# A change to a kernel

A Trainium2 kernel in Tile for eight cores. Each change is traced through the code before it is run; then its result is given, and at the end why.

## The inputs

From the reference program:

~~~python
D_MODEL = 1024
BATCH = 1
SEQ = 512
DEPTH = 1
CHUNK = 64
HEAD_DIM = 64
A_HEADS = 8
A_LEFT_CHUNKS = 8
A_BAND = (A_LEFT_CHUNKS + 1) * CHUNK
A_MAX_REL = 128
B_Q_HEADS = 8
B_KV_HEADS = 2
B_GROUP = B_Q_HEADS // B_KV_HEADS
B_WINDOW = 128
B_BAND_CHUNKS = B_WINDOW // CHUNK
B_BAND = B_BAND_CHUNKS * CHUNK
D_A = A_HEADS * HEAD_DIM
D_BQ = B_Q_HEADS * HEAD_DIM
D_BKV = B_KV_HEADS * HEAD_DIM
N_BRANCH = 2
D_IN = 3 * D_A + D_BQ + 2 * D_BKV + N_BRANCH * D_MODEL
D_FF = ((8 * D_MODEL // 3 + 255) // 256) * 256
ROPE_THETA = 10000.0
RMS_EPS = 1e-6
FFN_RES = 0.5
NEG_INF = -1e30
kernel_name = "hybrid_chunked_relbias_swa_sink_macaron"
_drawn_inputs = setup_float32
def setup_float32(seed: int = 0) -> dict:
    key = jax.random.key(0)
    ks = jax.random.split(key, 16)
    f32 = jnp.float32
    def w(k, shape, fan_in):
        return jax.random.normal(k, shape, f32) * (fan_in ** -0.5)
    def gain(k):
        return 1.0 + 0.02 * jax.random.normal(k, (DEPTH, D_MODEL), f32)
    return {
        "x": jax.random.normal(ks[0], (BATCH, SEQ, D_MODEL), f32),
        "g_ffn1": gain(ks[1]),
        "w_ffn1_gu": w(ks[2], (DEPTH, D_MODEL, 2 * D_FF), D_MODEL),
        "w_ffn1_down": w(ks[3], (DEPTH, D_FF, D_MODEL), D_FF),
        "g_mix": gain(ks[4]),
        "w_in": w(ks[5], (DEPTH, D_MODEL, D_IN), D_MODEL),
        "a_rel_bias": 0.5 * jax.random.normal(ks[6], (DEPTH, A_HEADS, 2 * A_MAX_REL + 1), f32),
        "b_sinks": jax.random.normal(ks[7], (DEPTH, B_Q_HEADS), f32),
        "w_branch_a": w(ks[8], (DEPTH, D_A, D_MODEL), D_A),
        "w_branch_b": w(ks[9], (DEPTH, D_BQ, D_MODEL), D_BQ),
        "w_out": w(ks[10], (DEPTH, D_MODEL, D_MODEL), D_MODEL),
        "g_ffn2": gain(ks[11]),
        "w_ffn2_gu": w(ks[12], (DEPTH, D_MODEL, 2 * D_FF), D_MODEL),
        "w_ffn2_down": w(ks[13], (DEPTH, D_FF, D_MODEL), D_FF),
        "g_final": 1.0 + 0.02 * jax.random.normal(ks[14], (D_MODEL,), f32),
    }
def setup_float32(seed=0):
    import zlib
    import numpy as np
    out = dict(_drawn_inputs(seed))
    spreads = {}
    factors = {'g_ffn1': 6.101, 'g_mix': 8.0, 'b_sinks': 8.0, 'g_ffn2': 7.181, 'g_final': 2.873}
    for name, (base, spread) in spreads.items():
        noise = np.random.default_rng([zlib.crc32(name.encode()), seed]).standard_normal(out[name].shape)
        drawn = base * np.exp(spread * noise) if base else spread * noise
        out[name] = __import__('jax').numpy.asarray(drawn.astype(out[name].dtype))
    for name, factor in factors.items():
        out[name] = (out[name] * factor).astype(out[name].dtype)
    return out
def setup_inputs():
    return {k: jnp.asarray(v).astype(jnp.bfloat16) for k, v in setup_float32(0).items()}
~~~

## The kernel

This version passes the check below.

~~~python
import numpy as np
import concourse.bass as bass
import concourse.tile as tile
from concourse import mybir
BF = mybir.dt.bfloat16
F16 = mybir.dt.float16
F32 = mybir.dt.float32
I32 = mybir.dt.int32
AF = mybir.ActivationFunctionType
AL = mybir.AluOpType
GROUPS = [list(range(8))]
CORES = ("core_a", "core_b", "hbm")
D, S, HB = 1024, 512, 256
FF, FC = 2816, 352
NEG = -1e30
RSQRT_MAGIC = 1597463007.0
PS_SCALE = 1.0 / 16.0
def input_shard_spec():
    return {
        "w_ffn1_down": (None, CORES, None),
        "w_ffn2_down": (None, CORES, None),
        "a_rel_bias": (None, CORES, None),
        "b_sinks": (None, CORES),
        "w_branch_a": (None, None, CORES),
        "w_branch_b": (None, None, CORES),
        "w_out": (None, CORES, None),
    }
TP, TC, TS, TE = 0, 64, 64 + 512, 64 + 1024
def _tables():
    t = np.zeros((128, TE + 32), np.float32)
    for i in range(32):
        t[64 + i + 32, TP + i] = -1.0
        t[64 + i, TP + i + 32] = 1.0
    inv = 10000.0 ** (-np.arange(32, dtype=np.float32) / 32)
    ang = np.arange(512, dtype=np.float32)[None, :] * inv[:, None].astype(np.float32)
    t[64:96, TC:TC + 512] = np.cos(ang)
    t[96:128, TC:TC + 512] = np.cos(ang)
    t[64:96, TS:TS + 512] = np.sin(ang)
    t[96:128, TS:TS + 512] = np.sin(ang)
    for p in range(128):
        t[p, TE + p % 32] = 1.0
    return t.astype(np.float16)
def kernel(tc, ins, outs):
    nc = tc.nc
    out = outs[0]
    x = ins["x"]
    tab_d = nc.inline_tensor(_tables(), name="const_tables")
    with (
        tc.sbuf_pool(name="cst", bufs=1) as cst,
        tc.sbuf_pool(name="big", bufs=1) as big,
        tc.sbuf_pool(name="wk", bufs=2) as wk,
        tc.psum_pool(name="ps", bufs=8) as ps,
        tc.tile_pool(name="dr", bufs=1, space=bass.MemoryType.DRAM) as dr,
    ):
        pid = nc.sync.partition_id()
        def bank(shape=(128, 512), dt=F32):
            return ps.tile(list(shape), dt, name="bk", tag="bk")
        P2 = range(2)
        a2a_src = [[[big.tile([128, 8, 4, 32], F16, name=f"as{s}{h}{p}") for p in P2] for h in P2] for s in range(3)]
        a2a_dst = [[[big.tile([128, 8, 128], F16, name=f"ad{s}{h}{p}") for p in P2] for h in P2] for s in range(3)]
        ag_src = [[[cst.tile([128, 4, 32], F16, name=f"gs{s}{h}{p}") for p in P2] for h in P2] for s in range(2)]
        ag_dst = [[[big.tile([128, 8, 128], F16, name=f"gd{s}{h}{p}") for p in P2] for h in P2] for s in range(2)]
        r_src = [[cst.tile([128, 32], F32, name=f"rs{s}{h}") for h in P2] for s in range(2)]
        r_dst = [[big.tile([128, 8, 32], F32, name=f"rd{s}{h}") for h in P2] for s in range(2)]
        o_src = [cst.tile([128, 256], F16, name=f"os{h}") for h in P2]
        o_dst = [big.tile([128, 8, 256], F16, name=f"od{h}") for h in P2]
        y_src = [cst.tile([128, 256], BF, name=f"ys{h}") for h in P2]
        y_dst = [big.tile([128, 8, 256], BF, name=f"yd{h}") for h in P2]
        shared = [t[:] for g in (a2a_dst + ag_dst) for l in g for t in l] + [t[:] for g in (r_dst + [o_dst, y_dst]) for t in g]
        with tc.collective(replica_groups=GROUPS, shared_outs=shared, sems=30) as cc, tc.manual_schedule():
            sem_i = [0]
            def exch(dst, src, **kw):
                sem = cc.sems[sem_i[0]]
                sem_i[0] += 1
                inc = cc.remote_dma_broadcast_einops(dst, src, remote_sem=sem, **kw)
                cc.wait_inc(sem, inc, acquire=[dst])
            nc.scalar.preload_act_table(AF.Silu)
            gl1 = cst.tile([8, 128], BF, name="gl1")
            gl = cst.tile([24, 128], BF, name="gl")
            sinkb = cst.tile([128, 1], BF, name="sinkb")
            x_sb = [big.tile([128, D], BF, name=f"x{t}") for t in range(4)]
            xr = x[0].rearrange("(t p) d -> p t d", p=128)
            nc.scalar.dma_start(out=gl1[:], in_=ins["g_ffn1"][0].rearrange("(k p) -> k p", p=128))
            nc.scalar.dma_start(out=x_sb[0][:], in_=xr[:, 0, :])
            nc.scalar.dma_start(out=x_sb[1][:], in_=xr[:, 1, :])
            def hold(dma, inst):
                tc.add_manual_dep(dma.ins, inst.ins.name, mybir.DependencyInfo(mybir.DependencyClass.Sync, mybir.DependencyReason.DATA), reason="pace")
            class GU:
                def __init__(self, w, tiles):
                    self.v = w[0].rearrange("(k p) (e f) -> p k e f", p=128, e=2)
                    self.t = tiles
                def load(self, c, after=None):
                    for e in P2:
                        d = nc.sync.dma_start(out=self.t[c][:, :, e, :], in_=self.v[:, 2 * c:2 * c + 2, e, bass.ds(pid * FC, FC)])
                        if after is not None:
                            hold(d, after)
                def w(self, k, e, j, n):
                    return self.t[k // 2][:, k % 2, e, j * 128:j * 128 + n]
            wdn_t = big.tile([128, 3, D], BF, name="wdn")
            def load_dn(w, after=None):
                wt = wdn_t
                for d in (
                    nc.sync.dma_start(out=wt[:, 0:2, :], in_=w[0, 0:256, :].rearrange("(k p) n -> p k n", p=128)),
                    nc.sync.dma_start(out=wt[0:96, 2, :], in_=w[0, 256:352, :]),
                ):
                    if after is not None:
                        hold(d, after)
                return wt
            wgu_t = [big.tile([128, 2, 2, FC], BF, name=f"wgu{c}") for c in range(4)]
            w1 = GU(ins["w_ffn1_gu"], wgu_t)
            w2 = GU(ins["w_ffn2_gu"], wgu_t)
            w1.load(0)
            w1.load(1)
            w1.load(2)
            w1.load(3)
            for t in (2, 3):
                nc.sync.dma_start(out=x_sb[t][:], in_=xr[:, t, :])
            wd1 = load_dn(ins["w_ffn1_down"])
            xo = cst.tile([64, D], BF, name="xo")
            xv = x[0].rearrange("(h r i) d -> h r i d", h=2, r=8)
            for h in P2:
                nc.sync.dma_start(out=xo[h * 32:(h + 1) * 32, :], in_=xv[h, bass.ds(pid, 1), :, :])
            for i, nm in enumerate(("g_mix", "g_ffn2")):
                nc.sync.dma_start(out=gl[i * 8:(i + 1) * 8, :], in_=ins[nm][0].rearrange("(k p) -> k p", p=128))
            nc.sync.dma_start(out=gl[16:24, :], in_=ins["g_final"].rearrange("(k p) -> k p", p=128))
            nc.sync.dma_start(out=sinkb[:], in_=ins["b_sinks"][0:1, 0:1].to_broadcast([128, 1]))
            win = [big.tile([128, 8, 128], BF, name=f"win{i}") for i in range(5)]
            wv = ins["w_in"][0].rearrange("(k p) n -> p k n", p=128)
            kvh = pid // 4
            def load_win(i, after=None):
                pieces = {
                    0: ((0, 64, pid * 64), (64, 64, pid * 64 + 1536)),
                    1: ((0, 64, pid * 64 + 512), (64, 64, kvh * 64 + 2048)),
                    2: ((0, 64, pid * 64 + 1024), (64, 64, kvh * 64 + 2176)),
                    3: ((0, 128, pid * 128 + 2304),),
                    4: ((0, 128, pid * 128 + 3328),),
                }[i]
                for off, n, src in pieces:
                    d = nc.sync.dma_start(out=win[i][:, :, off:off + n], in_=wv[:, :, bass.ds(src, n)])
                    if after is not None:
                        hold(d, after)
            load_win(0)
            tab = cst.tile([128, TE + 32], F16, name="tab")
            nc.sync.dma_start(out=tab[:], in_=tab_d[:, :])
            perm = tab[64:128, TP:TP + 64]
            sel = tab[:, TE:TE + 32]
            cos, sin = tab[64:128, TC:TC + 512], tab[64:128, TS:TS + 512]
            rb = ins["a_rel_bias"]
            rext = dr.tile([1, 640], BF, name="rext")
            r0 = rb[0, 0:1, 256:257]
            rx = lambda a, ap: bass.AP(rext[:].tensor, rext[0:1, a:a + 1].offset, ap)
            nc.sync.dma_start(out=rext[:, 0:256], in_=rb[0, 0:1, 1:257])
            nc.sync.dma_start(out=rx(256, [[1, 384], [1, 1]]), in_=bass.AP(r0.tensor, r0.offset, [[0, 384], [1, 1]]))
            btr = cst.tile([128, 512], BF, name="btr")
            identb = cst.tile([128, 128], BF, name="identb")
            ident = cst.tile([128, 128], F16, name="ident")
            identf = cst.tile([128, 128], F32, name="identf")
            ones = cst.tile([128, 128], BF, name="ones")
            onesf = cst.tile([128, 128], F32, name="onesf")
            nc.gpsimd.memset(ones[:], 1.0)
            nc.gpsimd.affine_select(out=identb[:], in_=ones[:], compare_op=AL.is_equal, fill=0.0, base=0, pattern=[[-1, 128]], channel_multiplier=1)
            warm = cst.tile([128, 512], BF, name="warm")
            nc.vector.memset(warm[:], 0.0)
            nc.vector.memset(onesf[:], 1.0)
            nc.vector.tensor_copy(out=ident[:], in_=identb[:])
            nc.vector.tensor_copy(out=identf[:], in_=identb[:])
            maskb = cst.tile([128, 256], BF, name="maskb")
            nc.vector.memset(maskb[:], 0.0)
            nc.vector.memset(maskb[:, 0:64], NEG)
            nc.vector.memset(maskb[64:128, 64:128], NEG)
            nc.vector.memset(maskb[0:64, 192:256], NEG)
            def keep_warm(n):
                t = bank()
                for _ in range(n):
                    nc.tensor.matmul(t[:], warm[:, 0:128], warm[:], start=True, stop=True)
            keep_warm(8)
            gt1 = cst.tile([128, 8], F32, name="gt1")
            gt = cst.tile([128, 24], F32, name="gt")
            def gcol(i, p):
                return gt[:, (i - 1) * 8 + 4 * p:(i - 1) * 8 + 4 * p + 4].unsqueeze(2).to_broadcast([128, 4, 32])
            def rsqrt_steps(y_ap, ss_ap, shape):
                xm = wk.tile(shape, F32, name="xm")
                y = wk.tile(shape, F32, name="ry")
                a = wk.tile(shape, F32, name="ra")
                v = nc.vector
                al = 64.0 / 9.0
                return [
                    lambda: v.tensor_scalar(out=xm[:], in0=ss_ap, scalar1=al / D, scalar2=al * 1e-6, op0=AL.mult, op1=AL.add),
                    lambda: v.tensor_scalar(out=y[:].bitcast(I32), in0=xm[:].bitcast(I32), scalar1=-0.5, scalar2=RSQRT_MAGIC, op0=AL.mult, op1=AL.add),
                    lambda: v.tensor_tensor(out=a[:], in0=y[:], in1=y[:], op=AL.mult),
                    lambda: v.tensor_tensor(out=xm[:], in0=a[:], in1=xm[:], op=AL.mult),
                    lambda: v.scalar_tensor_tensor(out=a[:], in0=xm[:], scalar=-10.0 / 3.0, in1=xm[:], op0=AL.add, op1=AL.mult),
                    lambda: v.scalar_tensor_tensor(out=y_ap, in0=a[:], scalar=5.0, in1=y[:], op0=AL.add, op1=AL.mult),
                ]
            def run(*fs):
                r = None
                for f in fs:
                    r = f()
                return r
            xT = [big.tile([128, 8, HB], F16, name=f"xT{h}") for h in P2]
            Rx = [big.tile([128, HB], F32, name=f"Rx{h}") for h in P2]
            def x_transpose(h, c):
                tp = bank((128, 4, 256), BF)
                for j in range(4):
                    for t in P2:
                        k = 4 * c + j
                        nc.tensor.transpose(tp[:, j, t * 128:(t + 1) * 128], x_sb[2 * h + t][:, k * 128:(k + 1) * 128], identb[:])
                def ev(j):
                    k = 4 * c + j
                    if c == 0:
                        nc.vector.tensor_scalar(out=xT[h][:, k, :], in0=tp[:, j, :], scalar1=gt1[:, k:k + 1], scalar2=None, op0=AL.mult)
                    else:
                        nc.scalar.activation(xT[h][:, k, :], tp[:, j, :], AF.Copy, scale=gt1[:, k:k + 1])
                return [lambda j=j: ev(j) for j in range(4)]
            def x_squares(h, t):
                if t == 0:
                    xss[h] = wk.tile([128, 2], F32, name="ssx")
                junk = wk.tile([128, D], BF, name="junk")
                nc.scalar.activation(junk[:], x_sb[2 * h + t][:], AF.Square, accum_out=xss[h][:, t:t + 1])
            xss = [None, None]
            def x_newton(h):
                rs = wk.tile([128, 2], F32, name="rsx")
                return rs, rsqrt_steps(rs[:], xss[h][:], [128, 2])
            def x_diag(rs):
                dg = wk.tile([128, 2, 128], F32, name="dgx")
                nc.vector.tensor_scalar(out=dg[:, 0, :], in0=identf[:], scalar1=rs[:, 0:1], scalar2=None, op0=AL.mult)
                nc.scalar.activation(dg[:, 1, :], identf[:], AF.Copy, scale=rs[:, 1:2])
                return dg
            def x_scale_bcast(h, dg):
                rp = bank()
                nc.tensor.matmul(rp[:, 0:256], onesf[:], dg[:].rearrange("p a b -> p (a b)"), start=True, stop=True)
                if h == 0:
                    nc.vector.tensor_copy(out=Rx[h][:], in_=rp[:, 0:256])
                else:
                    nc.scalar.copy(Rx[h][:], rp[:, 0:256])
            def ffn_mm(wgu, j, e, uT, ks, tile_=None):
                n = min(128, FC - j * 128)
                t = bank() if tile_ is None else tile_
                for k in ks:
                    nc.tensor.matmul(t[0:n, 0:HB], wgu.w(k, e, j, n), uT(k), start=k == 0, stop=k == 7)
                return t
            def act_tile():
                return [wk.tile([128, HB], F16, name=f"act{j}") for j in range(3)]
            def ffn_ev(g, u, j, R, act, sr_eng=None):
                n = min(128, FC - j * 128)
                gn = wk.tile([128, HB], F32, name="gn")
                sg = wk.tile([128, HB], F32, name="sg")
                sr = wk.tile([128, HB], F32, name="sr")
                def f_gn():
                    nc.vector.tensor_tensor(out=gn[0:n], in0=g[0:n, 0:HB], in1=R[0:n], op=AL.mult)
                    nc.scalar.activation(sg[0:n], gn[0:n], AF.Silu)
                def f_sr():
                    (sr_eng or nc.vector).tensor_tensor(out=sr[0:n], in0=sg[0:n], in1=R[0:n], op=AL.mult)
                def f_act():
                    return nc.vector.tensor_tensor(out=act[j][0:n], in0=u[0:n, 0:HB], in1=sr[0:n], op=AL.mult)
                return f_gn, f_sr, f_act
            def send_a2a(s, h, p):
                exch(a2a_dst[s][h][p][:], a2a_src[s][h][p][:].rearrange("p s k i -> p s (k i)"), rearrange="R p S f -> S p R f")
            def ffn_down(s, h, p, wdn, act, weave=(), hook=None):
                weave = list(weave)
                ts = [bank() for _ in range(4)]
                if p == 0:
                    order = [(kt, j) for kt in range(3) for j in range(4)]
                else:
                    order = [(kt, j) for j in range(4) for kt in range(3)]
                for i, (kt, j) in enumerate(order):
                    if i == 8 and hook is not None:
                        hook()
                    n = min(128, FC - kt * 128)
                    nc.tensor.matmul(ts[j][:, 0:HB], wdn[0:n, kt, (4 * p + j) * 128:(4 * p + j + 1) * 128], act[kt][0:n], start=kt == 0, stop=kt == 2)
                src = a2a_src[s][h][p]
                for j in range(4):
                    o, i = src[:, :, j, :], ts[j][:, 0:HB].rearrange("p (s i) -> p s i", s=8)
                    if j % 2:
                        for _ in range(3):
                            if weave:
                                weave.pop(0)()
                        last = nc.vector.tensor_scalar(out=o, in0=i, scalar1=PS_SCALE, scalar2=None, op0=AL.mult)
                    else:
                        nc.scalar.activation(o, i, AF.Copy, scale=PS_SCALE)
                run(*weave)
                send_a2a(s, h, p)
                return last
            hT = [[cst.tile([128, 4, 32], F32, name=f"hT{h}{p}") for p in P2] for h in P2]
            sqs = {}
            def tree(s, h, p, pe=False):
                res = 0.5 if s == 1 else 0.5 / PS_SCALE
                r = a2a_dst[s][h][p]
                hf = hT[h][p][:].rearrange("p k i -> p (k i)")
                v = nc.vector
                if pe:
                    t3 = bank()
                    for k in range(8):
                        nc.tensor.matmul(t3[:, 0:128], ident[:], r[:, k, :], start=k == 0, stop=k == 7)
                    steps = []
                else:
                    t1 = wk.tile([128, 4, 128], F16, name="t1")
                    t2 = wk.tile([128, 2, 128], F16, name="t2")
                    t3 = wk.tile([128, 128], F32, name="t3")
                    steps = [
                        lambda: v.tensor_tensor(out=t1[:], in0=r[:, 0:4, :], in1=r[:, 4:8, :], op=AL.add),
                        lambda: v.tensor_tensor(out=t2[:], in0=t1[:, 0:2, :], in1=t1[:, 2:4, :], op=AL.add),
                        lambda: v.tensor_tensor(out=t3[:], in0=t2[:, 0, :], in1=t2[:, 1, :], op=AL.add),
                    ]
                sq = wk.tile([128, 4, 32], BF, name=f"sq{p}")
                sqs[(s, h, p)] = sq
                def f_h():
                    i = v.scalar_tensor_tensor(out=hf, in0=t3[:, 0:128], scalar=res, in1=hf, op0=AL.mult, op1=AL.add)
                    nc.scalar.activation(sq[:].rearrange("p k i -> p (k i)"), hf, AF.Square)
                    return i
                def f_ag():
                    i = v.tensor_tensor(out=ag_src[s][h][p][:], in0=hT[h][p][:], in1=gcol(s + 1, p), op=AL.mult)
                    exch(ag_dst[s][h][p][:], ag_src[s][h][p][:].rearrange("p k i -> p (k i)"), repeat="R p f -> S p R f")
                    return i
                steps.append(f_h)
                if s < 2:
                    steps.append(f_ag)
                return steps
            def sums(s, h):
                ss = bank()
                for k in range(8):
                    nc.tensor.matmul(ss[:, 0:32], ones[:], sqs[(s, h, k // 4)][:, k % 4, :], start=k == 0, stop=k == 7)
                return ss
            def newton(s, h, ss):
                st = rsqrt_steps(r_src[s][h][:], ss[:, 0:32], [128, 32])
                def f_send():
                    i = st[-1]()
                    exch(r_dst[s][h][:], r_src[s][h][:], repeat="R p f -> S p R f")
                    return i
                return st[:-1] + [f_send]
            def R_of(s, h):
                return r_dst[s][h][:].rearrange("p r i -> p (r i)")
            def gathered(s, h):
                return lambda k: ag_dst[s][h][k // 4][:, :, (k % 4) * 32:(k % 4 + 1) * 32]
            QK = [big.tile([128, 2, HB], F16, name=f"QK{h}") for h in P2]
            QKB = [big.tile([128, 2, HB], F16, name=f"QKB{h}") for h in P2]
            V = [big.tile([128, 2, 128], F16, name=f"V{h}") for h in P2]
            gate = [[None, None], [None, None]]
            def w_mm(h, i, t=None, ks=range(8)):
                t = bank() if t is None else t
                u = gathered(0, h)
                for k in ks:
                    nc.tensor.matmul(t[:, 0:HB], win[i][:, k, :], u(k), start=k == 0, stop=k == 7)
                return t
            def qk_ev(h, q, k):
                return [
                    (lambda i=i, t=t: nc.vector.tensor_tensor(out=QK[h][:, i, :], in0=t[:, 0:HB], in1=R_of(0, h), op=AL.mult))
                    for i, t in ((0, q), (1, k))
                ]
            def rope_mul(h):
                hs = slice(h * HB, (h + 1) * HB)
                qc = wk.tile([128, 2, HB], F16, name="qc")
                qs = wk.tile([128, 2, HB], F16, name="qs")
                nc.vector.tensor_tensor(out=qc[64:128], in0=QK[h][64:128], in1=cos[:, hs].unsqueeze(1).to_broadcast([64, 2, HB]), op=AL.mult)
                nc.vector.tensor_tensor(out=qs[64:128], in0=QK[h][64:128], in1=sin[:, hs].unsqueeze(1).to_broadcast([64, 2, HB]), op=AL.mult)
                return qc, qs
            def rope_mm(h, qc, qs):
                t = bank()
                nc.tensor.matmul(t[64:128, :], ident[64:128, 64:128], qc[64:128].rearrange("p a b -> p (a b)"), start=True, stop=False)
                nc.tensor.matmul(t[64:128, :], perm, qs[64:128].rearrange("p a b -> p (a b)"), start=False, stop=True)
                nc.scalar.copy(QKB[h][64:128].rearrange("p a b -> p (a b)"), t[64:128, :])
            def v_ev(h, t):
                vts = wk.tile([128, HB], F16, name="vts")
                nc.vector.tensor_tensor(out=vts[:], in0=t[:, 0:HB], in1=R_of(0, h), op=AL.mult)
                return vts
            def v_tr(h, vts):
                vp = bank((128, 2, 128), F16)
                for j in P2:
                    nc.tensor.transpose(vp[:, j, :], vts[:, j * 128:(j + 1) * 128], ident[:])
                nc.scalar.copy(V[h][:], vp[:])
            def gate_ev(h, e, t):
                gn = wk.tile([128, HB], F32, name="gn")
                gt_t = cst.tile([128, HB], F16, name=f"gate{h}{e}")
                nc.vector.tensor_tensor(out=gn[:], in0=t[:, 0:HB], in1=R_of(0, h), op=AL.mult)
                nc.scalar.activation(gt_t[:], gn[:], AF.Tanh, scale=0.5)
                gate[h][e] = gt_t
            nsink = cst.tile([128, 1], F32, name="nsink")
            bt = cst.tile([128, 512], BF, name="bt")
            sbB = [cst.tile([128, 257], F32, name=f"sbB{t}") for t in range(4)]
            def attn_consts():
                nc.vector.tensor_scalar(out=nsink[:], in0=sinkb[:], scalar1=-1.0, scalar2=None, op0=AL.mult)
                for t in range(4):
                    n = 128 if t == 0 else 256
                    nc.vector.tensor_copy(out=sbB[t][:, n:n + 1], in_=nsink[:])
                bl = btr[:, 511:512]
                nc.vector.tensor_scalar(out=bt[:], in0=bass.AP(bl.tensor, bl.offset, [list(bl.ap[0]), [-1, 512]]), scalar1=8.0, scalar2=None, op0=AL.mult)
                nc.vector.memset(bt[0:64, 448:512], NEG)
            class Unit:
                def __init__(self, t, br):
                    self.t, self.br, self.h = t, br, t // 2
                    self.k0 = 0 if br == 0 else max(0, t - 1)
                    self.nk = t + 1 - self.k0
                    self.n = self.nk * 128
                def s(self):
                    src = QK if self.br == 0 else QKB
                    pr = slice(self.br * 64, self.br * 64 + 64)
                    self.sp = bank()
                    qs = slice((self.t % 2) * 128, (self.t % 2) * 128 + 128)
                    kt = self.k0
                    while kt <= self.t:
                        hh = kt // 2
                        ke = min(self.t + 1, 2 * hh + 2)
                        nc.tensor.matmul(self.sp[:, (kt - self.k0) * 128:(ke - self.k0) * 128], src[self.h][pr, 0, qs], src[hh][pr, 1, (kt % 2) * 128:(kt % 2) * 128 + (ke - kt) * 128], start=True, stop=True)
                        kt = ke
                def mx(self):
                    n = self.n
                    self.nm = wk.tile([128, 1], F32, name=f"nm{self.br}")
                    if self.br == 0:
                        self.sb = wk.tile([128, 512], F32, name="sb")
                        b_ap = bt[:, 512 - n:512]
                    else:
                        self.sb = sbB[self.t]
                        b_ap = maskb[:, 256 - n:256]
                    nc.vector.tensor_tensor_reduce(out=self.sb[:, 0:n], in0=self.sp[:, 0:n], in1=b_ap, scale=-0.125, scalar=(3e38 if self.br == 0 else nsink[:]), op0=AL.add, op1=AL.min, accum_out=self.nm[:])
                def ex(self):
                    n = self.n + self.br
                    self.p = wk.tile([128, 513], F16, name=f"p{self.br}")
                    self.sm = wk.tile([128, 1], F32, name=f"sm{self.br}")
                    return nc.scalar.activation(self.p[:, 0:n], self.sb[:, 0:n], AF.Exp, bias=self.nm[:], scale=-1.0, accum_out=self.sm[:])
                def nr(self):
                    rc = wk.tile([128, 1], F32, name=f"rc{self.br}")
                    self.pn = wk.tile([128, 512], F16, name=f"pn{self.br}")
                    nc.vector.reciprocal(out=rc[:], in_=self.sm[:])
                    nc.vector.tensor_scalar(out=self.pn[:, 0:self.n], in0=self.p[:, 0:self.n], scalar1=rc[:], scalar2=None, op0=AL.mult)
                def tr(self, eng):
                    pt = bank((128, 4, 128), F16)
                    for j in range(self.nk):
                        nc.tensor.transpose(pt[:, j, :], self.pn[:, j * 128:(j + 1) * 128], ident[:])
                    self.pts = wk.tile([128, 4, 128], F16, name=f"pts{self.br}")
                    if eng is nc.scalar:
                        eng.copy(self.pts[:, 0:self.nk, :], pt[:, 0:self.nk, :])
                    else:
                        eng.tensor_copy(out=self.pts[:, 0:self.nk, :], in_=pt[:, 0:self.nk, :])
                def pv(self, o):
                    pr = slice(self.br * 64, self.br * 64 + 64)
                    tl = self.t % 2
                    for j in range(self.nk):
                        kt = self.k0 + j
                        nc.tensor.matmul(o[pr, tl * 128:(tl + 1) * 128], V[kt // 2][:, kt % 2, self.br * 64:self.br * 64 + 64], self.pts[:, j, :], start=j == 0, stop=j == self.nk - 1)
            def attn_out(h, o):
                i = nc.scalar.copy(o_src[h][:], o[:, 0:HB])
                exch(o_dst[h][:], o_src[h][:], repeat="R p f -> S p R f")
                return i
            def branch_mm(h, mid=None):
                g = o_dst[h]
                ya, yb = bank(), bank()
                for r in range(8):
                    if r == 4 and mid is not None:
                        mid()
                    nc.tensor.matmul(ya[:, 0:HB], wbr[0:64, r, :], g[0:64, r, :], start=r == 0, stop=r == 7)
                    nc.tensor.matmul(yb[:, 0:HB], wbr[64:128, r, :], g[64:128, r, :], start=r == 0, stop=r == 7)
                ma = wk.tile([128, HB], F16, name="ma")
                mb = wk.tile([128, HB], F16, name="mb")
                mg = wk.tile([128, HB], F16, name="mg")
                return mg, [
                    lambda: nc.vector.scalar_tensor_tensor(out=ma[:], in0=gate[h][0][:], scalar=1.0, in1=ya[:, 0:HB], op0=AL.add, op1=AL.mult),
                    lambda: nc.vector.scalar_tensor_tensor(out=mb[:], in0=gate[h][1][:], scalar=1.0, in1=yb[:, 0:HB], op0=AL.add, op1=AL.mult),
                    lambda: nc.vector.tensor_tensor(out=mg[:], in0=ma[:], in1=mb[:], op=AL.add),
                ]
            def w_out(h, mg):
                tiles = []
                for q in range(4):
                    t = bank((128, 2, HB))
                    for j in P2:
                        nc.tensor.matmul(t[:, j, :], wo[:, (2 * q + j) * 128:(2 * q + j + 1) * 128], mg[:], start=True, stop=True)
                    tiles.append(t)
                done = []
                def ev():
                    p = len(done)
                    src = a2a_src[1][h][p]
                    for q in P2:
                        o = src[:, :, 2 * q:2 * q + 2, :].rearrange("p s j i -> p j s i")
                        i = tiles[2 * p + q][:].rearrange("p j (s i) -> p j s i", s=8)
                        if q:
                            last = nc.vector.tensor_copy(out=o, in_=i)
                        else:
                            nc.scalar.copy(o, i)
                    send_a2a(1, h, p)
                    done.append(last)
                    return last
                return ev
            epst = cst.tile([128, 1], F32, name="epst")
            def final_hg(h, p):
                hg = wk.tile([128, 4, 32], F16, name=f"hgf{p}")
                nc.vector.tensor_tensor(out=hg[:], in0=hT[h][p][:], in1=gcol(3, p), op=AL.mult)
                return hg
            def final_t(tp, p, hg):
                for kk in range(4):
                    k = 4 * p + kk
                    q = k // 2
                    nc.tensor.transpose(tp[32 * q:32 * q + 32, (k % 2) * 128:(k % 2) * 128 + 128], hg[:, kk, :], ident[:], tile_position=(0, 32 * q))
            def final_ss(ss):
                junk = wk.tile([128, 32], F32, name="junk2")
                ssc = wk.tile([128, 1], F32, name="ssc")
                nc.vector.tensor_tensor_reduce(out=junk[:], in0=ss[:, 0:32], in1=sel, scale=1.0, scalar=0.0, op0=AL.mult, op1=AL.add, accum_out=ssc[:])
                return ssc
            def final_r(ss):
                ssc = final_ss(ss)
                rs = wk.tile([128, 1], F32, name="rsf")
                sd = wk.tile([128, 1], F32, name="sd")
                nc.scalar.activation(sd[:], ssc[:], AF.Sqrt, scale=1.0 / D, bias=epst[:])
                nc.vector.reciprocal(out=rs[:], in_=sd[:])
                return rs
            def final_o(h, tp, rs):
                nc.vector.tensor_scalar(out=y_src[h][:], in0=tp[:], scalar1=rs[:], scalar2=None, op0=AL.mult)
            def final_send(h):
                for p in P2:
                    pr = slice(64 * p, 64 * p + 64)
                    exch(y_dst[h][pr], y_src[h][pr], repeat="R p f -> S p R f")
            def store(h, after=None):
                for q in range(4):
                    d = (nc.scalar if q % 2 else nc.sync).dma_start(out=out[0, h * HB:(h + 1) * HB, q * 256:(q + 1) * 256].rearrange("(r p) d -> p r d", p=32), in_=y_dst[h][32 * q:32 * q + 32])
                    if after is not None:
                        hold(d, after)
            xh = [(lambda k: xT[0][:, k, :]), (lambda k: xT[1][:, k, :])]
            gt_ps = bank((128, 8), BF)
            nc.tensor.transpose(gt_ps[:], gl1[:], identb[0:8, 0:8])
            nc.vector.tensor_copy(out=gt1[:], in_=gt_ps[:])
            x_squares(0, 0)
            x_squares(0, 1)
            for ev in x_transpose(0, 0):
                ev()
            for ev in x_transpose(0, 1):
                ev()
            rs0, st = x_newton(0)
            run(*st)
            dg = x_diag(rs0)
            gu = [[bank(), bank()], [bank(), bank()]]
            for c in range(4):
                if c == 3:
                    x_scale_bcast(0, dg)
                for j in P2:
                    for e in P2:
                        ffn_mm(w1, j, e, xh[0], (2 * c, 2 * c + 1), gu[j][e])
            act = act_tile()
            g = ffn_mm(w1, 2, 0, xh[0], range(8))
            u = ffn_mm(w1, 2, 1, xh[0], range(8))
            x_squares(1, 0)
            gn0, sr0, ac0 = ffn_ev(gu[0][0], gu[0][1], 0, Rx[0], act)
            gn1, sr1, ac1 = ffn_ev(gu[1][0], gu[1][1], 1, Rx[0], act, nc.gpsimd)
            gn2, sr2, ac2 = ffn_ev(g, u, 2, Rx[0], act)
            run(gn0, gn1, sr0, sr1, ac0, gn2, ac1, sr2, ac2)
            x_squares(1, 1)
            for ev in x_transpose(1, 0) + x_transpose(1, 1):
                ev()
            rs1, st = x_newton(1)
            l0 = ffn_down(0, 0, 0, wd1, act, st)
            dg1 = x_diag(rs1)
            load_win(1, l0)
            nc.sync.dma_start(out=btr[:], in_=rx(0, [[1, 128], [1, 512]]))
            gt_ps = bank((128, 24), BF)
            nc.tensor.transpose(gt_ps[:], gl[:], identb[0:24, 0:24])
            xop = bank((128, 8, 64), BF)
            for k in range(8):
                nc.tensor.transpose(xop[:, k, :], xo[:, k * 128:(k + 1) * 128], identb[0:64, 0:64])
            nc.vector.tensor_copy(out=gt[:], in_=gt_ps[:])
            l1 = ffn_down(0, 0, 1, wd1, act)
            x_scale_bcast(1, dg1)
            for h in P2:
                for p in P2:
                    nc.vector.tensor_copy(out=hT[h][p][:], in_=xop[:, 4 * p:4 * p + 4, h * 32:(h + 1) * 32])
            load_win(2, l1)
            def gu(wgu, j, uT, R, act, mid=None):
                g = ffn_mm(wgu, j, 0, uT, range(8))
                r = mid() if mid is not None else None
                u = ffn_mm(wgu, j, 1, uT, range(8))
                return ffn_ev(g, u, j, R, act) + ((r,) if mid is not None else ())
            act = act_tile()
            gn, sr, ac = gu(w1, 0, xh[1], Rx[1], act)
            t = tree(0, 0, 0)
            run(t[0], gn, t[1], t[2], sr, t[3], t[4], ac)
            attn_consts()
            nc.vector.memset(epst[:], 1e-6)
            gn, sr, ac = gu(w1, 1, xh[1], Rx[1], act)
            t = tree(0, 0, 1)
            run(t[0], gn, t[1], t[2], sr, t[3])
            hold_a = t[4]()
            ac()
            gn, sr, ac = gu(w1, 2, xh[1], Rx[1], act)
            n = newton(0, 0, sums(0, 0))
            gn()
            nc.scalar.preload_act_table(AF.Exp)
            run(*n[0:3], sr, *n[3:5], ac)
            n[5]()
            load_win(3, hold_a)
            q = w_mm(0, 0, None, range(4))
            k = w_mm(0, 1, None, range(4))
            load_win(4, ffn_down(0, 1, 0, wd1, act))
            w_mm(0, 0, q, range(4, 8))
            w_mm(0, 1, k, range(4, 8))
            run(*qk_ev(0, q, k))
            qc, qs = rope_mul(0)
            i = ffn_down(0, 1, 1, wd1, act)
            wbr = big.tile([128, 8, 128], BF, name="wbr")
            wo = big.tile([128, D], BF, name="wo")
            hold(nc.sync.dma_start(out=wbr[0:64, :, :], in_=ins["w_branch_a"][0].rearrange("(r k) n -> k r n", k=64)), i)
            nc.sync.dma_start(out=wbr[64:128, :, :], in_=ins["w_branch_b"][0].rearrange("(r k) n -> k r n", k=64))
            A = [Unit(t, 0) for t in range(4)]
            B = [Unit(t, 1) for t in range(4)]
            A[0].s()
            A[1].s()
            rope_mm(0, qc, qs)
            A[0].mx()
            A[0].ex()
            A[1].mx()
            A[1].ex()
            run(*tree(0, 1, 0, True))
            A[0].nr()
            B[0].s()
            B[1].s()
            B[0].mx()
            B[0].ex()
            B[1].mx()
            B[1].ex()
            A[1].nr()
            v = w_mm(0, 2)
            vts = v_ev(0, v)
            i = run(*tree(0, 1, 1, True))
            w2.load(0, i)
            A[0].tr(nc.scalar)
            A[1].tr(nc.scalar)
            v_tr(0, vts)
            B[0].nr()
            B[1].nr()
            ga = w_mm(0, 3)
            B[0].tr(nc.vector)
            B[1].tr(nc.scalar)
            ss = sums(0, 1)
            o = bank()
            for un in (A[0], A[1], B[0], B[1]):
                un.pv(o)
            i = attn_out(0, o)
            hold(nc.sync.dma_start(out=wo[:], in_=ins["w_out"][0]), i)
            w2.load(1)
            w2.load(2)
            wd2 = load_dn(ins["w_ffn2_down"])
            run(*newton(0, 1, ss))
            gate_ev(0, 0, ga)
            q1 = w_mm(1, 0)
            k1 = w_mm(1, 1)
            gb = w_mm(0, 4)
            run(*qk_ev(1, q1, k1))
            qc, qs = rope_mul(1)
            gate_ev(0, 1, gb)
            mg, ops = branch_mm(0)
            A[2].s()
            A[3].s()
            rope_mm(1, qc, qs)
            run(*ops)
            A[2].mx()
            w0 = w_out(0, mg)
            w0()
            A[2].ex()
            w2.load(3, w0())
            A[3].mx()
            A[3].ex()
            B[2].s()
            B[3].s()
            v1 = w_mm(1, 2)
            B[2].mx()
            B[2].ex()
            B[3].mx()
            B[3].ex()
            A[2].nr()
            A[3].nr()
            ga = w_mm(1, 3)
            run(*tree(1, 0, 0, True))
            A[2].tr(nc.scalar)
            A[3].tr(nc.scalar)
            B[2].nr()
            B[3].nr()
            t1 = tree(1, 0, 1, True)
            vts = v_ev(1, v1)
            run(*t1)
            v_tr(1, vts)
            B[2].tr(nc.vector)
            B[3].tr(nc.vector)
            ss = sums(1, 0)
            o = bank()
            for un in (A[2], A[3], B[2], B[3]):
                un.pv(o)
            gb = w_mm(1, 4)
            run(*newton(1, 0, ss))
            attn_out(1, o)
            nc.scalar.preload_act_table(AF.Silu)
            gate_ev(1, 0, ga)
            gate_ev(1, 1, gb)
            act = act_tile()
            uT, R = gathered(1, 0), R_of(1, 0)
            gn, sr, ac = gu(w2, 0, uT, R, act)
            run(gn, sr, ac)
            box = []
            gn, sr, ac, _ = gu(w2, 1, uT, R, act, lambda: box.append(branch_mm(1)))
            mg, ops = box[0]
            gn()
            run(*ops)
            w1o = w_out(1, mg)
            run(sr, ac)
            w1o()
            w1o()
            gn, sr, ac = gu(w2, 2, uT, R, act)
            run(gn, sr, ac)
            ffn_down(2, 0, 0, wd2, act, (), lambda: run(*tree(1, 1, 0, True), *tree(1, 1, 1, True)))
            n = newton(1, 1, sums(1, 1))
            ffn_down(2, 0, 1, wd2, act, n)
            act = act_tile()
            uT, R = gathered(1, 1), R_of(1, 1)
            gn, sr, ac = gu(w2, 0, uT, R, act)
            t = tree(2, 0, 0)
            run(gn, t[0], t[1], sr, t[2], ac, t[3])
            hg = [final_hg(0, 0)]
            gn, sr, ac = gu(w2, 1, uT, R, act)
            t = tree(2, 0, 1)
            run(gn, t[0], t[1], sr, t[2], ac, t[3])
            hg.append(final_hg(0, 1))
            gn, sr, ac = gu(w2, 2, uT, R, act)
            ss = sums(2, 0)
            tp = bank((128, 256), F16)
            for p in P2:
                final_t(tp, p, hg[p])
            run(gn, sr, ac)
            ssc = final_ss(ss)
            rs = wk.tile([128, 1], F32, name="rsf0")
            ffn_down(2, 1, 0, wd2, act, rsqrt_steps(rs[:], ssc[:], [128, 1]))
            final_o(0, tp, rs)
            ffn_down(2, 1, 1, wd2, act)
            nc.scalar.preload_act_table(AF.Sqrt)
            final_send(0)
            keep_warm(5)
            i0 = run(*tree(2, 1, 0, True))
            store(0, i0)
            hg0 = final_hg(1, 0)
            tp = bank((128, 256), F16)
            t1 = tree(2, 1, 1, True)
            final_t(tp, 0, hg0)
            run(*t1)
            ss = sums(2, 1)
            hg1 = final_hg(1, 1)
            final_t(tp, 1, hg1)
            rs = final_r(ss)
            final_o(1, tp, rs)
            final_send(1)
            store(1)
~~~

## The check

Each version is built for the chip and then run in the instruction-level simulator with its race detector on. The run must end, and the outputs must be finite and agree with the reference within bounds. A version can fail by a data race, a semaphore race, a deadlock, NaN or inf, wrong values, a read of memory that it has not written, or a refusal by the build. The simulator fills memory that was never written with NaN and refuses most reads of bytes that still belong to an earlier tile. Tile gives a tile its slot at its first write; tiles of one tag take their slots in the order in which the code first writes them, while other ready work may be reordered; a deadlock over slots is found when the kernel is built.

## Change 1, to the kernel above

~~~diff
--- before.py
+++ after.py
@@ -417,10 +417,14 @@
                     self.p = wk.tile([128, 513], F16, name=f"p{self.br}")
                     self.sm = wk.tile([128, 1], F32, name=f"sm{self.br}")
                     return nc.scalar.activation(self.p[:, 0:n], self.sb[:, 0:n], AF.Exp, bias=self.nm[:], scale=-1.0, accum_out=self.sm[:])
-                def nr(self):
+                def nr(self, pre=None, mid=None):
+                    if pre is not None:
+                        pre()
                     rc = wk.tile([128, 1], F32, name=f"rc{self.br}")
                     self.pn = wk.tile([128, 512], F16, name=f"pn{self.br}")
                     nc.vector.reciprocal(out=rc[:], in_=self.sm[:])
+                    if mid is not None:
+                        mid()
                     nc.vector.tensor_scalar(out=self.pn[:, 0:self.n], in0=self.p[:, 0:self.n], scalar1=rc[:], scalar2=None, op0=AL.mult)
                 def tr(self, eng):
                     pt = bank((128, 4, 128), F16)
@@ -509,7 +513,7 @@
                     exch(y_dst[h][pr], y_src[h][pr], repeat="R p f -> S p R f")
             def store(h, after=None):
                 for q in range(4):
-                    d = (nc.scalar if q % 2 else nc.sync).dma_start(out=out[0, h * HB:(h + 1) * HB, q * 256:(q + 1) * 256].rearrange("(r p) d -> p r d", p=32), in_=y_dst[h][32 * q:32 * q + 32])
+                    d = (nc.scalar if h and q % 2 else nc.sync).dma_start(out=out[0, h * HB:(h + 1) * HB, q * 256:(q + 1) * 256].rearrange("(r p) d -> p r d", p=32), in_=y_dst[h][32 * q:32 * q + 32])
                     if after is not None:
                         hold(d, after)
             xh = [(lambda k: xT[0][:, k, :]), (lambda k: xT[1][:, k, :])]
@@ -620,12 +624,14 @@
             A[0].tr(nc.scalar)
             A[1].tr(nc.scalar)
             v_tr(0, vts)
-            B[0].nr()
-            B[1].nr()
+            nt = newton(0, 1, sums(0, 1))
+            B[0].nr(nt[0], nt[1])
+            run(nt[2])
+            B[1].nr(nt[3], nt[4])
             ga = w_mm(0, 3)
+            run(nt[5])
             B[0].tr(nc.vector)
             B[1].tr(nc.scalar)
-            ss = sums(0, 1)
             o = bank()
             for un in (A[0], A[1], B[0], B[1]):
                 un.pv(o)
@@ -634,14 +640,13 @@
             w2.load(1)
             w2.load(2)
             wd2 = load_dn(ins["w_ffn2_down"])
-            run(*newton(0, 1, ss))
             gate_ev(0, 0, ga)
             q1 = w_mm(1, 0)
             k1 = w_mm(1, 1)
             gb = w_mm(0, 4)
             run(*qk_ev(1, q1, k1))
+            gate_ev(0, 1, gb)
             qc, qs = rope_mul(1)
-            gate_ev(0, 1, gb)
             mg, ops = branch_mm(0)
             A[2].s()
             A[3].s()
@@ -663,16 +668,16 @@
             B[3].ex()
             A[2].nr()
             A[3].nr()
-            ga = w_mm(1, 3)
+            ga = w_mm(1, 3, None, range(4))
             run(*tree(1, 0, 0, True))
+            w_mm(1, 3, ga, range(4, 8))
+            run(*tree(1, 0, 1, True))
             A[2].tr(nc.scalar)
             A[3].tr(nc.scalar)
+            vts = v_ev(1, v1)
+            v_tr(1, vts)
             B[2].nr()
             B[3].nr()
-            t1 = tree(1, 0, 1, True)
-            vts = v_ev(1, v1)
-            run(*t1)
-            v_tr(1, vts)
             B[2].tr(nc.vector)
             B[3].tr(nc.vector)
             ss = sums(1, 0)
@@ -713,17 +718,20 @@
             t = tree(2, 0, 1)
             run(gn, t[0], t[1], sr, t[2], ac, t[3])
             hg.append(final_hg(0, 1))
-            gn, sr, ac = gu(w2, 2, uT, R, act)
-            ss = sums(2, 0)
+            box = []
+            gn, sr, ac, ss = gu(w2, 2, uT, R, act, lambda: sums(2, 0))
             tp = bank((128, 256), F16)
             for p in P2:
                 final_t(tp, p, hg[p])
-            run(gn, sr, ac)
+            rs = wk.tile([128, 1], F32, name="rsf0")
+            gn()
             ssc = final_ss(ss)
-            rs = wk.tile([128, 1], F32, name="rsf0")
-            ffn_down(2, 1, 0, wd2, act, rsqrt_steps(rs[:], ssc[:], [128, 1]))
+            st = rsqrt_steps(rs[:], ssc[:], [128, 1])
+            run(st[0], st[1], sr, st[2], st[3], ac)
+            ffn_down(2, 1, 0, wd2, act)
+            run(st[4], st[5])
+            ffn_down(2, 1, 1, wd2, act)
             final_o(0, tp, rs)
-            ffn_down(2, 1, 1, wd2, act)
             nc.scalar.preload_act_table(AF.Sqrt)
             final_send(0)
             keep_warm(5)
~~~

### Trace

1. Hunks in order.
 - `nr` gains `pre` and `mid`: `pre()` runs before the reciprocal, `mid()` between it and the scaling. Tags `rc*`, `pn*` keep shape and count.
 - `store`: `nc.scalar if h and q % 2 else nc.sync` puts all four half-0 stores on the sync queue. `y_dst[0]` and `out` are touched.
 - `newton(0, 1, sums(0, 1))` moves up, its six steps spread over B[0].nr, B[1].nr and after `ga`. One bank, tags `xm`/`ry`/`ra`, `r_src[0][1]`, `r_dst[0][1]` and one collective semaphore.
 - `gate_ev(0, 1, gb)` goes before `rope_mul(1)`: tag `gn`, bank `gb`.
 - `ga = w_mm(1, 3, ...)` is split around `tree(1, 0, 0, True)`; `tree(1, 0, 1, True)` comes before the A transposes, `v_ev`/`v_tr` before B[2].nr.
 - Tail: `sums(2, 0)` becomes the `mid` of the last `gu`; Newton steps are spread; `final_o(0, tp, rs)` moves behind `ffn_down(2, 1, 1, ...)`.

2. `nr`. Every other call passes nothing, so both branches are skipped. For B[0], `nt[0]` and `nt[1]` write `xm` and `ry`, while the reciprocal reads `sm1` and writes `rc1`; the buffers are disjoint. `newton` returns `st[:-1] + [f_send]`, which is five plus one, so `nt[0]` to `nt[5]` exist. They run in order 0,1 | 2 | 3,4 | 5, each once. Each intermediate is written before its reader: `xm` by step 0, `y` by 1, `a` by 2, `xm` again by 3, `a` by 4, `r_src` by 5. The Trainium skill warns that the VectorE drain does not protect a same-engine read after write; Tile places those waits, and these are ordinary tiles inside its tracking.

3. Are the squares ready for the earlier `sums(0, 1)`? It reads `sqs[(0, 1, 0)]` and `sqs[(0, 1, 1)]`. Both entries are written by ACT in `f_h` of the two `tree(0, 1, p, True)` calls, which stand above: `run(*tree(0, 1, 0, True))` and `i = run(*tree(0, 1, 1, True))`. Tag `sq0` holds 2 buffers, and the older occupant (0,0,0) was read long before. The names match.

4. Does the earlier send collide on a semaphore? `exch` takes `cc.sems[sem_i[0]]` and increments a Python counter at build time. The newton exchange now takes the index that `attn_out(0, o)` had, and attn_out takes the next one. Every core builds the same sequence, so sender and waiter agree. Count: a2a 3·2·2 = 12, ag 2·2·2 = 8, r 4, o 2, y 4, total 30 = `sems=30`; no call was added or lost. `r_dst[0][1]` and `r_src[0][1]` are used by this exchange alone, so a peer arriving early finds nothing still in use there. Its readers, `qk_ev(1, ...)` and later, stand after the `wait_inc`.

5. Banks around that spot. In code order the first writes are: A0 pt, A1 pt, vp, ss, ga, B0 pt, B1 pt, o. The pts and vp each have a copy right behind them, ss is released by `nt[0]`, and only `ga` stays for `gate_ev(0, 0, ga)`. The old order carried `ss` past `attn_out`; the new one holds fewer banks. PE `sums` waits on ACT Squares placed ahead of the pts copies, so no cycle closes.

6. `gate_ev(0, 1, gb)` before `rope_mul(1)`. It reads `gb` (written by the `w_mm(0, 4)` above) and `R_of(0, 0)`, and writes a third-use `gn`. The two `gn` slots are released by Tanh on ACT, which waits only for DVE work already issued. `qc`/`qs` are untouched. `gate[0][1]` is set before `run(*ops)` reads it.

7. The split `ga`. `start=k == 0` is in the first half and `stop=k == 7` in the second, and `t=ga` is passed, so `t = bank() if t is None else t` keeps the same bank. In between, the tree runs its own group with a start flag. Could that start flag clear the bits of `ga`? The Trainium skill (PSUM page) states that a first matmul clears bits over its own 2 KiB bank only; `t3 = bank()` is another live tile, and each tile is padded to a bank. The open group survives. The halves read `ag_dst[0][1][0]` and `ag_dst[0][1][1]`, both already received.

8. Does moving `tree(1, 0, 1, True)` ahead of A[2].tr make PE wait on something behind it? It needs `a2a_dst[1][0][1]`, sent by the second `w0()` (`w2.load(3, w0())`). Its evacuations stand before A[3].mx on DVE and ACT on every core, and depend on nothing later. So the wait is satisfiable. `v1` was computed before and `v_ev` reads it once; ACT order is pts A2, pts A3, V[1], and `pv` comes after. Open banks here: v1, ga, a t3 or two, and one or two pts, at most six.

9. Stores. `h and q % 2` is 0 for h = 0, so sync is used; for h = 1 it is `q % 2`. Both engines were already DMA issuers. All four half-0 DMAs still get `hold(d, i0)` and read `y_dst[0]` under its acquire. `final_send(0)` precedes them on every core and `i0` does not need them, so sync cannot be blocked for ever. Sources and destinations are disjoint slices.

10. Tail unpack. `gu` with `mid` returns the three functions plus `(r,)`, so `gn, sr, ac, ss` fits four values. `sums(2, 0)` reads `sqs[(2, 0, 0/1)]`, written by `t[3]` of both trees above. `box = []` is idle. `rs` (`rsf0`) is allocated before `rsqrt_steps(rs[:], ...)`, written by `st[5]`, and read by `final_o` afterward. Steps 0 to 5 run once each; `ac` runs before `ffn_down(2, 1, 0)` reads `act[2]`. No other user of `xm`/`ry`/`ra` lies between `st[3]` and `st[4]`.

11. The suspicious place: `tp` now lives across both ffn_downs. First-write order: g, ss, u, tp, d0..d3, e0..e3. If slots were a strict ring of 8, e3 would take the slot of tp, whose last reader `final_o` follows the e evacuations on DVE: a cycle. Is it a ring? Tile takes slots from a free pool. The earlier code confirms it: there `ga = w_mm(1, 3)` is followed by t3, A2 pt, A3 pt, t3, vp, B2 pt, B3 pt, then `ss` as the ninth, and `ga` is read only after `newton(1, 0, ss)`. A ring would have deadlocked that passing version.

12. With a free pool, count at e3: tp 1, e0..e3 4, and at most d0..d3 4. That could be nine if no d were freed, but all d evacuations are issued inside `ffn_down(2, 1, 0)`, before any e evacuation, and depend only on the d matmuls. g, ss and u were released by `gn`, `final_ss` and `ac`. So the e tiles at worst wait for a d to drain. `st[4]`, `st[5]` wait for no bank. `keep_warm` and the tree banks come after e releases, and `final_o` follows without needing PE.

13. Value check: `final_o(0, tp, rs)` still precedes `final_send(0)`, so `y_src[0]` is written before it is sent. The Newton constants and `sel` sum are unchanged. Table preload of Sqrt comes after the last Silu, which is in `gn()`.

14. Weighing. The code is a reordering in which each moved read still follows its writer, the 30 exchanges stay consistent, and no two open accumulations share a bank. The riskiest new access is `tp` held across eight ffn_down banks; it closes on the free-pool allocation and on the d evacuations preceding the e ones. A pass is forecast.

Verdict before the run: it passes the check (chance of passing: 90 in 100).

### Result

The version passed the check.

## Why change 1 passed

A near version read memory that it had not written, or went out of bounds:

~~~text
concourse.bass_interp.WorkerFailure: Worker process crashed during simulation: 1 (exit code 1), 3 (exit code 1), 4 (exit code 1)
Worker 1 raised RuntimeError: Attempt to read data for sbuf tensor xm_820 (id: 190) accessed memory that's potentially conflicting with
- xm_428 (line 182, id: 136)
(The other workers' errors are in this exception's `raised`, and on stderr.)
~~~

From that version to this one:

~~~diff
--- before.py
+++ after.py
@@ -418,5 +418,5 @@
                     self.sm = wk.tile([128, 1], F32, name=f"sm{self.br}")
                     return nc.scalar.activation(self.p[:, 0:n], self.sb[:, 0:n], AF.Exp, bias=self.nm[:], scale=-1.0, accum_out=self.sm[:])
-                def nr(self, mid=None, pre=None):
+                def nr(self, pre=None, mid=None):
                     if pre is not None:
                         pre()
~~~

The call `B[0].nr(nt[0], nt[1])` passes its steps by position, so the order of the parameters decides which step runs first. `def nr(self, pre=None, mid=None)` binds `nt[0]` to `pre` and `nt[1]` to `mid`. `if pre is not None: pre()` therefore writes `xm` before the reciprocal, and `mid()` reads `xm` into `y` after it. B[1] gets `nt[3]` and `nt[4]` in order too, with `run(nt[2])` between.

In the near version the signature was `(mid=None, pre=None)`, so `nt[1]` ran first. It read `xm` before any write had given that tile its slot in this use. The message shows it: a read for `xm_820` touched bytes potentially conflicting with the earlier `xm_428`. The same swap would run `nt[4]` before `nt[3]`.

The rule comes from the check's text: a tile takes its slot at its first write, and most reads of bytes that still belong to an earlier tile are refused.

The other delicate place is `tp`, held over both `ffn_down` calls. Each call allocates four banks, and the first call's evacuations are issued before the second call's, so the banks come free.

On a chip. No chip run of this version is shown, and a pass in the simulator leaves that open.

The trace in hindsight. The forecast was right. Step 2 decided it: it bound `nt[0]` and `nt[1]` to the two parameters and ran the six steps in order. Step 6 is false in "a third-use `gn`": half 0 and half 1 of the first FFN already take three each, and `gate_ev(0, 0, ga)` a seventh, so this is the eighth use. It also names Tanh for both slots, but the sixth use is read by Silu and only the seventh by Tanh. Its conclusion stands, since each `gn` is read by the ACT instruction issued with it. Step 11 inferred slot allocation from the passing code. The pass settles its doubt about `tp`, and that of step 8 about the moved tree.

To carry over. When steps of a chain are handed to a helper as positional callbacks, bind them against the signature and check that the step that first writes each temporary runs before the step that reads it.
